# A change to a kernel

A Trainium2 kernel in raw Bass. Each change is traced through the code before it is run; then its result is given, and at the end why.

## The inputs

From the reference program:

~~~python
D_MODEL = 1024
BATCH = 1
SEQ = 1024
DEPTH = 2
DEC_BATCH = 8
DEC_SEQ = 1
PAST_LEN = 4096
PAGE_SIZE = 128
N_A_LAYERS = DEPTH // 2
N_B_LAYERS = DEPTH - N_A_LAYERS
HEAD_DIM = 64
A_GROUPS = ((128, 1), (512, 4), (2048, 16))
N_GROUPS = len(A_GROUPS)
A_HEADS = D_MODEL // (2 * HEAD_DIM)
B_HEADS = D_MODEL // HEAD_DIM
B_KV_HEADS = 2
B_WINDOW = 128
D_FF = 2816
CONV_W = 3
ROPE_THETA = 10000.0
EPS = 1e-6
BLOCK = 128
kernel_name = "yoco_dilated_swa_sink_convffn_step"
_drawn_inputs = setup_inputs
def setup_inputs(seed: int = 0) -> dict:
    key = jax.random.key(seed)
    ks = iter(jax.random.split(key, 40))
    def nrm(shape, scale):
        return scale * jax.random.normal(next(ks), shape, jnp.float32)
    def gain(shape):
        return 1.0 + 0.05 * jax.random.normal(next(ks), shape, jnp.float32)
    def a_cache(window):
        return nrm((N_A_LAYERS, DEC_BATCH, 2, min(window, PAST_LEN), A_HEADS, HEAD_DIM), 1.0)
    tap_bias = (jnp.arange(CONV_W) == CONV_W - 1).astype(jnp.float32)[None, :, None]
    return {
        "x_prompt": nrm((BATCH, SEQ, D_MODEL), 1.0),
        "x_sample": nrm((DEC_BATCH, DEC_SEQ, D_MODEL), 1.0),
        "cache_a_kv_w128": a_cache(A_GROUPS[0][0]),
        "cache_a_kv_w512": a_cache(A_GROUPS[1][0]),
        "cache_a_kv_w2048": a_cache(A_GROUPS[2][0]),
        "cache_b_kv": nrm((DEC_BATCH, 2, min(B_WINDOW, PAST_LEN), B_KV_HEADS, HEAD_DIM), 1.0),
        "state_ffn_conv": nrm((DEPTH, DEC_BATCH, CONV_W - 1, 2 * D_FF), 1.0),
        "attn_norm_g": gain((DEPTH, D_MODEL)),
        "ffn_norm_g": gain((DEPTH, D_MODEL)),
        "a_w_in": nrm((N_A_LAYERS, D_MODEL, 3 * N_GROUPS * A_HEADS * HEAD_DIM), D_MODEL ** -0.5),
        "a_q_norm_g": gain((N_A_LAYERS, N_GROUPS, HEAD_DIM)),
        "a_k_norm_g": gain((N_A_LAYERS, N_GROUPS, HEAD_DIM)),
        "a_w_out": nrm((N_A_LAYERS, A_HEADS * HEAD_DIM, D_MODEL), (A_HEADS * HEAD_DIM) ** -0.5),
        "b_kv_norm_g": gain((D_MODEL,)),
        "b_w_kv": nrm((D_MODEL, 2 * B_KV_HEADS * HEAD_DIM), D_MODEL ** -0.5),
        "b_k_norm_g": gain((HEAD_DIM,)),
        "b_w_q": nrm((N_B_LAYERS, D_MODEL, B_HEADS * HEAD_DIM), D_MODEL ** -0.5),
        "b_q_norm_g": gain((N_B_LAYERS, HEAD_DIM)),
        "b_sinks": nrm((N_B_LAYERS, B_HEADS), 1.0),
        "b_w_out": nrm((N_B_LAYERS, B_HEADS * HEAD_DIM, D_MODEL), (B_HEADS * HEAD_DIM) ** -0.5),
        "ffn_w_up": nrm((DEPTH, D_MODEL, 2 * D_FF), D_MODEL ** -0.5),
        "ffn_conv_w": nrm((DEPTH, CONV_W, 2 * D_FF), 0.3) + tap_bias,
        "ffn_conv_b": nrm((DEPTH, 2 * D_FF), 0.02),
        "ffn_w_down": nrm((DEPTH, D_FF, D_MODEL), D_FF ** -0.5),
    }
def setup_inputs(seed=0):
    import zlib
    import numpy as np
    out = dict(_drawn_inputs(seed))
    spreads = {}
    factors = {'a_q_norm_g': 7.068, 'b_q_norm_g': 8.0, 'b_sinks': 7.785}
    for name, (base, spread) in spreads.items():
        noise = np.random.default_rng([zlib.crc32(name.encode()), seed]).standard_normal(out[name].shape)
        drawn = base * np.exp(spread * noise) if base else spread * noise
        out[name] = __import__('jax').numpy.asarray(drawn.astype(out[name].dtype))
    for name, factor in factors.items():
        out[name] = (out[name] * factor).astype(out[name].dtype)
    return out
~~~

## The kernel

This version passes the check below. Parts that the changes do not touch are left out, as marked.

~~~python
from contextlib import ExitStack
import numpy as np
import concourse.bass as bass
from concourse import mybir
F32 = mybir.dt.float32
F32R = mybir.dt.float32r
BF16 = mybir.dt.bfloat16
ALU = mybir.AluOpType
ACT = mybir.ActivationFunctionType
AX_X = mybir.AxisListType.X
P = 128
D = 1024
KC = D // P
SEQ = 1024
NS = 8
T = SEQ + NS
NT = 3
TH = T // NT
# ... lines 19 to 23 left out
NG = len(GROUPS)
A_PAIRS = 4
B_CHUNKS = 8
EPS = 1e-6
SCALE = HD ** -0.5
# ... lines 29 to 31 left out
A_CHUNKS = 36
NTILE = SEQ // P
U_QKV = RING
U_AOUT = U_QKV + A_CHUNKS
U_FFN0 = U_AOUT + 8
FFN_TURNS = FC // 2
FFN_UNITS = 6 * FFN_TURNS
U_KV = U_FFN0 + FFN_UNITS
U_BQ = U_KV + 2
U_BOUT = U_BQ + B_CHUNKS
U_FFN1 = U_BOUT + 8
U_END = U_FFN1 + FFN_UNITS
# ... lines 44 to 49 left out
def shape_constants():
# ... lines 51 to 61 left out
    spread = [i % 16 * 8 + i // 16, i // 32 * 32 + i % 16 * 2 + i % 32 // 16]
    valid = []
    for q in (x[:, None] for x in spread):
# ... lines 65 to 67 left out
    for n, v in enumerate(valid):
# ... lines 69 to 82 left out
def build(nc, a, outs):
    with ExitStack() as ctx:
        def sb(name, shape, dt=F32):
            return ctx.enter_context(nc.sbuf_tensor(name, shape, dt))
        def sem(name):
            return ctx.enter_context(nc.semaphore(name))
        hT = sb("hT", [P, KC, T])
        xh = sb("xh", [P, KC, T], F32R)
        xl = sb("xl", [P, KC, T], F32R)
# ... lines 92 to 102 left out
        rinv = sb("rinv", [P, T])
        norm_g = sb("norm_g", [P, 5, KC])
        head_g = sb("head_g", [P, 46])
        eps = sb("eps", [P, 1])
# ... lines 107 to 116 left out
        ones = cst[:, C_ONES:C_ONES + P]
# ... lines 118 to 143 left out
        w_used = sem("w_used")
        n_sq = sem("n_sq")
        n_mm = sem("n_mm")
        n_stat = sem("n_stat")
        n_add = sem("n_add")
        n_x = sem("n_x")
        n_hi = sem("n_hi")
        n_lo = sem("n_lo")
        n_lo_odd = sem("n_lo_odd")
        third_full = sem("third_full")
        acc_evac = sem("acc_evac")
        sq_split = sem("sq_split")
        qg_split = sem("qg_split")
        aux_split = sem("aux_split")
        ssq_ready = sem("ssq_ready")
        rot_ready = sem("rot_ready")
        ln_done = sem("ln_done")
        r_ready = sem("r_ready")
        rot_used = sem("rot_used")
        qk_step = sem("qk_step")
        chunk_out = sem("chunk_out")
        stored = [sem(f"stored{i}") for i in range(2)]
        res_full = sem("res_full")
        h_added = sem("h_added")
        first_full = sem("first_full")
# ... lines 169 to 174 stand in the diff
        fhi_ready = sem("fhi_ready")
        flo_ready = sem("flo_ready")
        tail_turned = sem("tail_turned")
        tail_set = sem("tail_set")
        tail_out = sem("tail_out")
        y_turned = sem("y_turned")
        y_set = sem("y_set")
        y_out = [sem(f"y_out{i}") for i in range(2)]
        copied = sem("copied")
        chain = sem("chain")
        class Dilated:
            def __init__(self):
                self.k_in = [sem(f"a_k_in{i}") for i in range(3)]
                self.q_in = [sem(f"a_q_in{i}") for i in range(2)]
                self.v_in = [sem(f"a_v_in{i}") for i in range(2)]
# ... lines 190 to 236 left out
        class Sample:
            def __init__(self, p, slots):
# ... lines 239 to 252 left out
                self.spread = sem(f"{p}_spread")
# ... lines 254 to 256 left out
        ZA, ZB = Sample("sa", 4), Sample("sb", 2)
# ... lines 258 to 267 left out
        def split_hi(act, u0, m=0, i=0):
            slot, u, use = unit_at(u0, m, i)
            act.wait_ge(w_landed[slot], 16 * use)
            act.wait_ge(w_used, u - RING + 1)
            act.copy(w_hi[:, slot, :], w_raw[:, slot, :]).then_inc(hi_ready, 1)
        def split_ahead(act, u0, m=0, i=0):
            if m or u0 + 2 < U_END:
                split_hi(act, u0 + 2, m, i)
        def split_lo(pool, u0, m=0, i=0):
            slot, u, _ = unit_at(u0, m, i)
            pool.wait_ge(hi_ready, u + 1)
            pool.tensor_tensor(w_lo[:, slot, :], w_raw[:, slot, :], w_hi[:, slot, :].bitcast(F32),
                               ALU.subtract).then_inc(lo_ready, 1)
        def units_pool(pool, u0, u1):
            loops = (u1 - u0) // RING
            if loops:
                with pool.Fori(0, loops) as i:
                    for e in range(RING):
                        split_lo(pool, u0 + e, RING, i)
            for u in range(u0 + RING * loops, u1):
                split_lo(pool, u)
        def product(pe, out, whi, wlo, ahi, alo, first, last):
            pe.matmul(out, whi, ahi, start=first, stop=False)
            pe.matmul(out, whi, alo, start=False, stop=False)
            return pe.matmul(out, wlo, ahi, start=False, stop=last)
# ... lines 293 to 305 stand in the diff
            return acc[:, 3 * (n % 2):3 * (n % 2) + 3, 0:TH]
        def wcols(w, c, width=P):
            return w.rearrange("(k p) (c n) -> p k c n", p=P, n=width)[:, :, c, :]
        w_in = a["a_w_in"].rearrange("l k n -> (l k) n")
        w_aout = a["a_w_out"].rearrange("l k n -> (l k) n")
        w_q = a["b_w_q"].rearrange("l k n -> (l k) n")
        w_bout = a["b_w_out"].rearrange("l k n -> (l k) n")
        XS = 4
        x_stage = carve(*[1024] * XS)
        y_stage = x_stage[0:2]
        conv_stage = carve(7 * T, 512, 512, 1024, 1024)[1:]
        cw_stage, st_stage = conv_stage[0:2], conv_stage[2:4]
        xp = a["x_prompt"].rearrange("b s d -> (b s) d")
        xsm = a["x_sample"].rearrange("b s d -> (b s) d")
        def rows_in_sp(sp):
# ... lines 321 to 332 left out
        def gains_sp(sp):
            gains = [a["attn_norm_g"][0], a["ffn_norm_g"][0], a["b_kv_norm_g"], a["attn_norm_g"][1],
                     a["ffn_norm_g"][1]]
            for n, g in enumerate(gains):
# ... lines 337 to 401 left out
        def rows_in_dve(v):
            v.memset(head_rows, 1.0).then_inc(gain_rows_set, 1)
            for n in range(NTILE + 1):
                v.wait_ge(x_turned, n + 1)
                rows = P if n < NTILE else NS
                for b in range(2):
                    v.tensor_copy(hT[:, 4 * b:4 * b + 4, P * n:P * n + rows],
# ... lines 409 to 412 left out
            v.tensor_copy(norm_g[:].rearrange("p n k -> p (n k)"), aux[:, 1, 64:64 + 5 * KC]).then_inc(gains_set, 1)
# ... lines 414 to 422 left out
        def consts_dve(v):
            v.memset(eps[:], EPS).then_inc(const_set, 1)
# ... lines 425 to 433 left out
            v.tensor_scalar(neg_sink[:], neg_sink[:], -1.0, None, ALU.mult).then_inc(const_set, 1)
            v.wait_ge(gains_set, 2)
            v.tensor_scalar(sink_col[:], sink_col[:], 1.0 / SCALE, None, ALU.mult).then_inc(const_set, 1)
# ... lines 437 to 439 left out
        def wait_normed(eng, n, k):
            eng.wait_ge((n_lo, n_lo_odd)[k % 2], KC // 2 * n + k // 2 + 1)
        def norm_lo(eng, n, k):
            eng.wait_ge(n_hi, 8 * n + k + 1)
            eng.tensor_tensor(xl[:, k, :], xf_n[k % XF], xh[:, k, :].bitcast(F32), ALU.subtract) \
                .then_inc((n_lo, n_lo_odd)[k % 2], 1)
        def norm_pool(pool, n):
            for k in range(1, KC, 2):
                norm_lo(pool, n, k)
        sq_n0, sq_n1, sq_sum = carve(7000, T, T, T)[1:]
        sq_n = [sq_n0, sq_n1]
        STAT = {0: 0, 1: 1, 2: 2, 4: 3}
        def square_act(act, n, k, ready):
            ready(act)
            if k > 1:
                act.wait_ge(n_add, 7 * STAT[n] + k - 2)
            act.activation(sq_sum if k == 0 else sq_n[k % 2], hT[:, k, :], ACT.Square).then_inc(n_sq, 1)
        def square_dve(v, n, k):
            v.wait_ge(n_sq, 8 * STAT[n] + k + 1)
            if k:
                v.wait_ge(n_add, 7 * STAT[n] + k - 1)
                v.tensor_tensor(sq_sum, sq_sum, sq_n[k % 2], ALU.add).then_inc(n_add, 1)
# ... lines 462 to 477 stand in the diff
                v.wait_ge(n_stat, 2 * STAT[n] + 2)
            for k in range(KC):
                if k >= XF:
                    wait_normed(v, n, k - XF)
                v.scalar_tensor_tensor(xf_n[k % XF], hT[:, k, :], norm_g[:, n, k:k + 1], rinv[:],
                                       ALU.mult, ALU.mult).then_inc(n_x, 1)
                if k % 2:
                    norm_lo(v, n, k - 1)
        CONV_AT = 27
        FIRST_SPLIT = 29
        CH = 2
        CH_B = CH + A_CHUNKS
        Q_B = 24
        qg, sq_p, rr, ob0, ob1, t1b, t2b, lnb = carve(T, T, T, T, T, 2 * TH, 2 * TH, 2 * TH)
        outb = [ob0, ob1]
        sq_hi, qg_hi, sq_lo, qg_lo = f_hi[:, 0, :], f_hi[:, 1, :], f_lo[:, 0, :], f_lo[:, 1, :]
        def third(x, t):
            return x[:, TH * t:TH * t + TH]
        def counts_pe(pe):
            pe.sem_inc(w_used, RING)
# ... lines 498 to 501 left out
        def proj_normed(pe, c, u0, n):
            pe.wait_ge(lo_ready, u0 + 1)
            pe.wait_ge(acc_evac, 3 * c - 3)
            for t, mm in enumerate(normed_product(pe, u0 % RING, n)):
                mm.then_inc(w_used if t == NT - 1 else third_full, 1)
        def proj_main(pe, c, k, u0, m, i, t):
# ... lines 508 to 513 left out
            for j in range(KC):
                mm = product(pe, acc_set(k)[:, t, :], w1[:, j, :], w2[:, j, :], third(xh[:, j, :], t),
                             third(xl[:, j, :], t), j == 0, j == KC - 1)
            mm.then_inc(w_used if t == NT - 1 else third_full, 1)
        def proj_aux(pe, c, q, t):
            for bank, m, hi, lo, n, used, ready in (
# ... lines 520 to 523 left out
                pe.matmul(aux[:, bank, 0:TH], m, third(hi, t), start=True, stop=False)
                pe.matmul(aux[:, bank, 0:TH], m, third(lo, t), start=False, stop=True) \
                    .then_inc(ready, 1)
        def proj_evac(act, c, k, u0, m, i, t, gain):
# ... lines 528 to 530 left out
            else:
                act.wait_ge(w_used, u + 1)
            act.wait_ge(chunk_out, 3 * c + t - 2)
            if gain is not None:
                act.activation(third(sq_p, t), acc_set(k)[:, t, :], ACT.Square)
                act.activation(third(qg, t), acc_set(k)[:, t, :], ACT.Copy, scale=gain).then_inc(acc_evac, 1)
                act.wait_ge(acc_evac, 3 * c + t + 1)
                act.copy(third(sq_hi, t), third(sq_p, t)).then_inc(sq_split, 1)
            else:
                act.copy(third(qg, t), acc_set(k)[:, t, :]).then_inc(acc_evac, 1)
        def proj_stat(act, q, t):
# ... lines 542 to 544 left out
            act.activation(s, aux[:, 0, 0:TH], ACT.Ln, bias=eps[:], scale=1.0 / HD).then_inc(ln_done, 1)
            act.wait_ge(ln_done, 3 * q + t + 1)
            act.activation(third(rr, t), s, ACT.Exp, scale=-0.5).then_inc(r_ready, 1)
        def proj_split(v, c, q, t):
# ... lines 549 to 552 left out
            v.tensor_tensor(third(qg_lo, t), third(qg, t), third(qg_hi, t).bitcast(F32), ALU.subtract) \
                .then_inc(aux_split, 1)
            v.wait_ge(sq_split, n + 1)
            v.tensor_tensor(third(sq_lo, t), third(sq_p, t), third(sq_hi, t).bitcast(F32), ALU.subtract) \
                .then_inc(aux_split, 1)
        def proj_dve(v, c, k, q, t):
# ... lines 559 to 567 left out
            v.tensor_tensor(s1, third(qg, t), third(rope[:, 0, :], t), ALU.mult).then_inc(qk_step, 1)
            v.wait_ge(rot_ready, 3 * q + t + 1)
            v.tensor_tensor(s2, aux[:, 1, 0:TH], third(rope[:, 1, :], t), ALU.mult).then_inc(rot_used, 1)
# ... lines 571 to 575 left out
            v.tensor_tensor(third(outb[k], t), s1, third(rr, t), ALU.mult).then_inc(chunk_out, 1)
# ... lines 577 to 644 left out
        def proj_b_pe(pe):
            norm_pe(pe, 2)
            proj_normed(pe, CH_B, U_KV, 2)
            for t in range(NT):
                proj_main(pe, CH_B + 1, 1, U_KV + 1, 0, 0, t)
# ... lines 650 to 657 left out
        def proj_b_act(act):
            split_ahead(act, U_KV)
            for t in range(NT):
                proj_evac(act, CH_B, 0, U_KV, 0, 0, t, head_g[:, 36:37])
            split_ahead(act, U_KV + 1)
            for t in range(NT):
                proj_stat(act, Q_B, t)
                proj_evac(act, CH_B + 1, 1, U_KV + 1, 0, 0, t, None)
            act.wait_ge(w_used, U_BQ)
# ... lines 667 to 675 left out
        def proj_b_dve(v):
# ... lines 677 to 683 left out
            norm_dve(v, 3)
# ... lines 685 to 692 left out
        def proj_b_sp(sp):
            for n in range(2 + B_CHUNKS):
                if n + 3 < 2 + B_CHUNKS:
                    load(sp, wcols(w_q, n + 1), U_KV + n + 3)
                else:
                    load(sp, wcols(w_bout, n + 3 - 2 - B_CHUNKS), U_KV + n + 3)
                store_chunk(sp, CH_B + n, n % 2, scratch[A_CHUNKS + n])
        ADDED = {"a": 0, 0: KC, "b": KC + KC * FFN_TURNS, 1: 2 * KC + KC * FFN_TURNS}
        def out_main(pe, n, banks, u0, half, kcs, parts, done):
# ... lines 702 to 705 left out
            for t in parts:
                for j in range(kcs):
                    mm = product(pe, banks[:, t - parts[0], :], w1[:, j, P * half:P * half + P],
                                 w2[:, j, P * half:P * half + P], third(xh[:, j, :], t), third(xl[:, j, :], t),
                                 j == 0, j == kcs - 1)
            mm.then_inc(done, 1)
        def add_to_h(v, n, k):
            v.tensor_tensor(thirds(hT[:, n, :]), thirds(hT[:, n, :]), acc_set(k), ALU.add).then_inc(h_added, 1)
        PIECES = 2 * KC
        def aout_first_pe(pe, n):
# ... lines 716 to 719 left out
            out_main(pe, n // 2, acc[:, 4 + n % 2:5 + n % 2, 0:TH], U_AOUT + n // 4, n // 2 % 2, 4, (n % 2,),
                     w_used if n % 4 == 3 else first_full)
        def aout_first_dve(v, n):
            if n % 4 == 3:
                v.wait_ge(w_used, U_AOUT + n // 4 + 1)
            else:
                v.wait_ge(first_full, 3 * (n // 4) + n % 4 + 1)
            h = third(hT[:, n // 2, :], n % 2)
            v.tensor_tensor(h, h, acc[:, 4 + n % 2, 0:TH], ALU.add).then_inc(first_added, 1)
        def aout_pe(pe):
            pe.wait_ge(ZA.fin, 1)
            for n in range(KC):
                if n >= 2:
                    pe.wait_ge(h_added, n - 1)
                out_main(pe, n, acc_set(n)[:, 2:3, :], U_AOUT + 4 + n // 2, n % 2, 4, (2,),
                         w_used if n % 2 else res_full)
        def aout_act(act):
            for n in range(3, 8):
                split_ahead(act, U_AOUT + n)
                if n >= 4:
# ... lines 740 to 747 stand in the diff
                    v.wait_ge(res_full, n // 2 + 1)
                else:
                    v.wait_ge(w_used, U_AOUT + 4 + n // 2 + 1)
                h = third(hT[:, n, :], 2)
# ... lines 752 to 758 stand in the diff
            for n in range(KC):
                if n >= 2:
                    pe.wait_ge(h_added, ADDED["b"] + n - 1)
                out_main(pe, n, acc_set(n), U_BOUT + n, 0, KC, (0, 1, 2), w_used)
        def bout_act(act):
            for n in range(KC):
# ... lines 765 to 778 stand in the diff
        u_ext, c_out = [ug, uv], [cg, cv]
        UPS = 4 * FFN_TURNS
        CONV_STEPS = 4
        TURN_STEPS = 4 * CONV_STEPS
        LAST = FFN_TURNS - 1
        class Turn:
            def __init__(self, l, i, last):
                self.l, self.i, self.last = l, i, last
                self.m = 0 if last else 6
                self.off = 6 * i if last else 0
                self.ii = 0 if last else i
                self.unit0 = [U_FFN0, U_FFN1][l]
                self.up = UPS * l + 4 * i
                self.added = ADDED[l] + KC * i
                self.res = 4 + 7 * FFN_TURNS * l + 7 * i
                self.f = 2 * FFN_TURNS * l + 2 * i
# ... lines 795 to 804 left out
        def up_pe(pe, unit, k):
# ... lines 806 to 809 left out
            for t in range(NT):
                for j in range(KC):
                    mm = product(pe, acc_set(k)[:, t, :], w1[:, j, :], w2[:, j, :], third(xh[:, j, :], t),
                                 third(xl[:, j, :], t), j == 0, j == KC - 1)
            mm.then_inc(w_used, 1)
        def ffn_turn_pe(pe, z):
            pe.wait_ge(h_added, z.added - 1)
            up_pe(pe, z.unit(1), 1)
            pe.wait_ge(h_added, z.added)
# ... lines 819 to 828 left out
            def down(n, e, t):
                s = slots[e]
                return product(pe, acc_set(k0 + n)[:, t, :], w_hi[:, s, P * n:P * n + P],
# ... lines 832 to 837 left out
                for t in range(NT):
                    down(n, 0, t)
            pe.wait_ge(flo_ready, z.f + 2)
            for n in range(KC):
                if n >= 2:
                    pe.wait_ge(h_added, z.added + n - 1)
                elif not z.last:
                    pe.wait_ge(up_evac, z.up + n + 4)
                for t in range(NT):
                    if n >= early:
                        m0 = down(n, 0, t)
                    m1 = down(n, 1, t)
                if n < KC - 1:
                    m1.then_inc(res_full, 1)
                else:
# ... lines 853 to 863 stand in the diff
            for s in range(5):
                mm = pe.transpose(aux[0:4 * FC, s // 4, P * (s % 4):P * (s % 4) + P],
                                  u_tail[:, 2 * s:2 * s + 2, :].rearrange("p a c -> p (a c)"), ident)
            mm.then_inc(tail_turned, 1)
        def up_evac_act(act, z, o, which, k):
            act.wait_ge(w_used, z.no(o) + 1)
            act.wait_ge(conv_out, z.up + o - 1)
            act.copy(thirds(u_ext[which][:, 2:U1]), acc_set(k)).then_inc(up_evac, 1)
        def gate_act(act, z, e):
            act.wait_ge(conv_out, z.up + 2 * e + 1)
            act.wait_ge(f_raw, z.f + e)
            act.activation(ebuf, cg, ACT.Silu).then_inc(e_ready, 1)
            act.wait_ge(f_raw, z.f + e + 1)
            act.wait_ge(w_used, z.no(1))
            act.copy(f_hi[:, e, :], fbuf).then_inc(fhi_ready, 1)
        def ffn_turn_act(act, z):
# ... lines 880 to 892 left out
            if z.last and z.l == 0:
                for k in range(KC):
                    square_act(act, 2, k, lambda e: e.wait_ge(h_added, ADDED["b"] - KC + k + 1))
            split_ahead(act, *z.unit(z.d0 + 1))
        def ffn_act(act, l):
            norm_act(act, 1 + 3 * l)
            act.preload_act_table_set("silu_and_others")
            u0 = [U_FFN0, U_FFN1][l]
            split_ahead(act, u0)
            act.wait_ge(w_used, u0 + 1)
            act.copy(thirds(u_ext[GATE][:, 2:U1]), acc_set(0)).then_inc(up_evac, 1)
            turns(act, l, ffn_turn_act)
            if l == 0:
                act.preload_act_table_set("natural_log_exp_and_others")
        def conv_dve(v, l, n, which, ch, s, products):
            u, c = u_ext[which], c_out[which]
            w = [cw[:, l, t, bass.ds(ch, 1)] for t in range(4)]
            state = [st_T[:, l, :, bass.ds(ch + 2 * FC * t, 1)] for t in range(2)]
# ... lines 911 to 916 stand in the diff
            v.scalar_tensor_tensor(c[:, 0:SEQ], u[:, 1:SEQ + 1], w[1], c[:, 0:SEQ], ALU.mult, ALU.add) \
                .then_inc(conv_step, 1)
            v.scalar_tensor_tensor(cs, state[1], w[1], cs, ALU.mult, ALU.add).then_inc(conv_step, 1)
            v.wait_ge(conv_step, s + 2)
            v.scalar_tensor_tensor(c[:, 0:SEQ], u[:, 0:SEQ], w[0], c[:, 0:SEQ], ALU.mult, ALU.add) \
                .then_inc(conv_step, 1)
            v.wait_ge(conv_step, s + 3)
            v.scalar_tensor_tensor(cs, state[0], w[0], cs, ALU.mult, ALU.add).then_inc(conv_out, 1)
        def gated_dve(v, z, e):
            v.wait_ge(conv_out, z.up + 2 * e + 2)
            v.wait_ge(e_ready, z.f + e + 1)
            v.wait_ge(flo_ready, z.f + e)
            v.tensor_tensor(fbuf, cv, ebuf, ALU.mult).then_inc(f_raw, 1)
            v.wait_ge(fhi_ready, z.f + e + 1)
            v.tensor_tensor(f_lo[:, e, :], fbuf, f_hi[:, e, :].bitcast(F32), ALU.subtract).then_inc(flo_ready, 1)
        def ffn_turn_dve(v, z):
# ... lines 933 to 936 left out
            conv_dve(v, l, z.up + 2, GATE, g + 1, s, z.f + 1)
            conv_dve(v, l, z.up + 3, VAL, FC + g + 1, s + CONV_STEPS, z.f + 1)
            gated_dve(v, z, 1)
            s += 2 * CONV_STEPS
            k0 = 0 if z.last else 1
            for n in range(KC):
                if n < KC - 1:
                    v.wait_ge(res_full, z.res + n + 1)
                else:
                    v.wait_ge(w_used, z.no(z.d0 + 1) + 1)
                add_to_h(v, n, k0 + n)
                if z.last and l == 0 and n:
                    square_dve(v, 2, n - 1)
            if not z.last:
                conv_dve(v, l, z.up + 4, GATE, g + 2, s, z.f + 2)
# ... lines 952 to 963 stand in the diff
            v.wait_ge(tail_out, 16 * TAILS * l)
            v.tensor_copy(tail_sb[0:4 * FC, 0:512], aux[0:4 * FC, 0, :]).then_inc(tail_set, 1)
            v.tensor_copy(tail_sb[0:4 * FC, 512:640], aux[0:4 * FC, 1, 0:P]).then_inc(tail_set, 1)
        TAILS = 1 + NS
        up_w = [a["ffn_w_up"][l] for l in range(2)]
        def down_unit(l, c):
            return a["ffn_w_down"][l].rearrange("(c p) (k n) -> c p k n", p=P, k=1)[c]
        CACHE_PIECES = (A_PAIRS, B_CHUNKS, 2 * FFN_TURNS + 1)
        ROW = 8 * HD
        caches = [a["cache_a_kv_w128"], a["cache_a_kv_w512"], a["cache_a_kv_w2048"]]
        out_caches = [outs["a_w128_sample"], outs["a_w512_sample"], outs["a_w2048_sample"]]
        def copy_piece(sp, g, n):
            kept, pieces = (GROUPS[g][0] - 1) * ROW, CACHE_PIECES[g]
            src = caches[g][0].rearrange("s x w h d -> (s x) (w h d)")[:, ROW:]
            dst = out_caches[g][0].rearrange("s x w h d -> (s x) (w h d)")[:, 0:kept]
# ... lines 979 to 990 left out
        def ffn_sp(sp, l):
            load(sp, wcols(up_w[l], 0), [U_FFN0, U_FFN1][l])
# ... lines 993 to 1002 left out
        STEPS_A = NG * NS // 2
# ... lines 1004 to 1009 left out
        s_qh, s_ql = [x[0:NS, 4:6, :].rearrange("p k t -> p (k t)")[:, 0:NG * CROW] for x in (xh, xl)]
        s_sel = xh[0:NS, 6, 0:NS * P].rearrange("p (s n) -> p s n", n=P)
# ... lines 1012 to 1029 left out
        a_og = [rope[:, 0, 0:SEQ], rope[:, 1, 0:SEQ], rinv[:, 0:SEQ]]
        k_stage = [w_raw[:, 1, 0:512], w_raw[:, 1, 512:1024]]
        assert U_AOUT % RING == 0
# ... lines 1033 to 1108 left out
        def rows_a(x, what):
# ... lines 1110 to 1114 left out
            return xh[:, r, 0:SEQ], xl[:, r, 0:SEQ]
# ... lines 1116 to 1154 left out
        def attn_a_loads(sp, x, what):
            if what == "q":
                if x > 1:
                    sp.wait_ge(DA.kq_lo, 2 * x)
                else:
                    sp.wait_ge(lo_ready, U_AOUT)
                sp.dma_start(raw_a(x, "q"), rows_in_scratch(0, x)).then_inc(DA.q_in[1], 16)
                return
            if x == 1:
                sp.wait_ge(lo_ready, U_AOUT + 1)
            elif x == 2:
                sp.wait_ge(w_used, U_AOUT)
# ... lines 1167 to 1170 left out
        def attn_a_sp(sp):
            outs_g = [outs["a_w128_prompt"], outs["a_w512_prompt"], outs["a_w2048_prompt"]]
            for k in range(-AHEAD, A_STEPS):
# ... lines 1174 to 1179 left out
                for x in range(1, A_GRP):
                    if k == (first_a(x - 1) + 2 if x > 1 else -3):
                        if x > 1:
                            wait_job(sp, ("v", x - 1, 1))
                        else:
                            sp.wait_ge(w_used, U_AOUT)
# ... lines 1186 to 1233 left out
        def scores_a_pe(pe, u):
# ... lines 1235 to 1242 left out
            for _, _, qc, kc, c, w in tiles_a(u):
                for n, (q, key) in enumerate(((qh, kh), (ql, kh), (qh, kl))):
# ... lines 1245 to 1324 left out
        def sample_rows_dve(v_, g):
# ... lines 1326 to 1331 left out
            v_.tensor_tensor(s_ql[:, q], bank_a(("sq", g))[0:NS, :], s_qh[:, q].bitcast(F32), ALU.subtract) \
# ... lines 1333 to 1356 left out
        def mask_a_dve(v_, u, e):
# ... lines 1358 to 1368 left out
            for _, t, _, _, c, w in tiles[per * e:per * e + per]:
                m0 = 4 * P if g == 2 else 2 * P * g + 2 * P - w
                mask = masks[:, m0:m0 + w]
                for h in range(2):
                    v_.tensor_tensor_reduce(a_s[:, u % 3, h, c:c + w], acc[:, 2 * (u % 2) + h, c:c + w], mask,
                                            scale=-SCALE, scalar=top[:], op0=ALU.add, op1=ALU.min,
# ... lines 1375 to 1417 left out
        def shares_pool(pool, i):
# ... lines 1419 to 1422 left out
            pool.tensor_tensor(a_e, n, a_min.unsqueeze(1).to_broadcast([16, NG, P]), ALU.subtract) \
                .then_inc(DA.w_step, 1)
        def shares_act(act, i):
            act.wait_ge(DA.w_step, 7 * i + 3)
            act.activation(a_e, a_e, ACT.Exp, scale=-1.0).then_inc(DA.w_exp, 1)
        def sums_pool(pool, i):
            d, s = a_st[:, :, 1, :], 7 * i + 3
            pool.wait_ge(DA.w_exp, 3 * i + 1)
            pool.tensor_tensor(d, d, a_e, ALU.mult).then_inc(DA.w_step, 1)
# ... lines 1432 to 1435 left out
        def sums_act(act, i):
            act.wait_ge(DA.w_step, 7 * i + 6)
            act.activation(a_min, a_min, ACT.Ln).then_inc(DA.w_exp, 1)
            act.wait_ge(DA.w_exp, 3 * i + 2)
            act.activation(a_min, a_min, ACT.Exp, scale=-1.0).then_inc(DA.w_exp, 1)
        def weights_pool(pool, i):
            pool.wait_ge(DA.w_exp, 3 * i + 3)
            pool.tensor_tensor(a_e, a_e, a_min.unsqueeze(1).to_broadcast([16, NG, P]), ALU.mult).then_inc(DA.w_step, 1)
        def weigh_dve(v_, i, g):
            for half in range(2):
# ... lines 1446 to 1451 left out
                v_.tensor_tensor(a_og[g][:, cols] if g else a_mix[:, cols], a_og[g][:, cols],
                                 bank_a(("w", i, g, half)), ALU.mult).then_inc(DA.out_dve, 1)
        def key_rows_dve(v_, n):
# ... lines 1455 to 1459 left out
            else:
                v_.wait_ge(lo_ready, U_AOUT + 2)
# ... lines 1462 to 1487 left out
        def split_a_act(act, x, what):
# ... lines 1489 to 1492 left out
            elif x:
                act.wait_ge(w_used, U_AOUT)
# ... lines 1495 to 1497 left out
        def split_a_lo(pool, x, what):
            hi, lo = rows_a(x, what)
            pool.wait_ge(DA.kq_hi, 2 * x + (what == "q") + 1)
            for to, of, h in zip(views_a(x, what, lo, True), views_a(x, what, raw_a(x, what), False),
                                 views_a(x, what, hi, True)):
                ins = pool.tensor_tensor(to, of, h.bitcast(F32), ALU.subtract)
            ins.then_inc(DA.kq_lo, 1)
        def exps_a_act(act, u, e):
# ... lines 1506 to 1509 left out
            for n in range(per * e, per * e + per):
                _, t, _, _, c, w = tiles[n]
                for h in range(2):
                    act.wait_ge(DA.masked, masked_to(u - 1) + 2 * n + h + 1)
                    y = a_s[:, u % 3, h, c:c + w]
                    act.activation(y, y, ACT.Exp, bias=stat_col(i, g, 0, h, t), scale=-1.0,
# ... lines 1516 to 1521 left out
        def mixed_act(act, i, half):
            cols = slice(HALF * half, HALF * half + HALF)
            act.wait_ge(DA.mixed, 4 * i + 2 + half + 1)
            act.copy(xh[:, i, cols], a_mix[:, cols]).then_inc(DA.o_hi, 1)
# ... lines 1526 to 1551 left out
        def attn_a_pool(pool):
            for k in range(-AHEAD, A_STEPS):
# ... lines 1554 to 1572 left out
                if 0 <= i < A_PAIRS and r == 9:
                    for half in range(2):
                        cols = slice(HALF * half, HALF * half + HALF)
                        pool.wait_ge(DA.o_hi, 2 * i + half + 1)
                        pool.tensor_tensor(xl[:, i, cols], a_mix[:, cols], xh[:, i, cols].bitcast(F32),
                                           ALU.subtract).then_inc(DA.o_lo, 1)
# ... lines 1579 to 1589 left out
        def attn_b_sp(sp):
            sp.wait_ge(w_used, U_BQ + B_CHUNKS)
# ... lines 1592 to 1596 left out
            def queries(c):
                sp.dma_start(xl[:, c, 0:SEQ].bitcast(F32), scratch[A_CHUNKS + 2 + c, :, 0:SEQ]) \
# ... lines 1599 to 1611 left out
        def kq_split(what, c):
            if what == "k":
                return f_hi[:, c, 0:SEQ], f_lo[:, c, 0:SEQ]
            return xh[:, c, 0:SEQ], xl[:, c, 0:SEQ]
# ... lines 1616 to 1620 left out
        def split_b_lo(v, n):
            hi, lo = kq_split(*split_order()[n])
            v.wait_ge(WB.kq_hi, n + 1)
            v.tensor_tensor(lo, lo.bitcast(F32), hi.bitcast(F32), ALU.subtract).then_inc(WB.kq_lo, 1)
# ... lines 1625 to 1630 left out
        def scores_b_pe(pe, u):
# ... lines 1632 to 1638 left out
            for e in range(2):
                t = 2 * v + e
                cols = key_cols(t)
                for n, (q, key) in enumerate(((xh, f_hi), (xl, f_hi), (xh, f_lo))):
# ... lines 1643 to 1693 left out
        def mask_b_dve(v_, u):
# ... lines 1695 to 1700 left out
            for e in range(2):
# ... lines 1702 to 1704 left out
                for h in range(2):
                    mask = masks[:, 5 * P + cols.start:5 * P + cols.stop]
                    v_.tensor_tensor_reduce(b_s[:, v, e, h, cols],
                                            acc[:, 2 * (u % 2) + h, 2 * P * e + cols.start:2 * P * e + 2 * P], mask,
                                            scale=-SCALE, scalar=neg_sink[:, 2 * c + h:2 * c + h + 1],
                                            op0=ALU.add, op1=ALU.min, accum_out=b_negm[:, v, e, h:h + 1]) \
                        .then_inc(WB.masked, 1)
        def attn_b_dve(v_):
# ... lines 1713 to 1724 left out
            for k in range(UNITS_B + 5):
# ... lines 1726 to 1734 left out
                if 0 <= k - 4 < UNITS_B and (k - 4) % 2:
                    c, b = divmod((k - 4) // 2, 2)
                    v_.wait_ge(WB.o_hi, 2 * c + b + 1)
                    v_.tensor_tensor(xl[:, c, 512 * b:512 * b + 512], aux[:, b, :],
                                     xh[:, c, 512 * b:512 * b + 512].bitcast(F32), ALU.subtract).then_inc(WB.o_lo, 1)
                if 0 <= k - 2 < UNITS_B and k % 2:
                    probs_out(v_, v_.tensor_copy, k - 2, 1, WB.pt_second_dve)
        def scale_b(eng, u, e, h, done):
            x = b_s[:, u % 4, e, h, key_cols(2 * (u % 4) + e)]
            eng.tensor_scalar(x, x, b_rec[:, u % 4, e, h:h + 1], None, ALU.mult).then_inc(done, 1)
# ... lines 1745 to 1758 left out
        def attn_b_act(act):
            split_b_act(act, 0)
            split_b_act(act, 1)
            for k in range(UNITS_B + 5):
                if 0 <= k - 4 < UNITS_B and (k - 4) % 2:
                    c, b = divmod((k - 4) // 2, 2)
                    act.wait_ge(WB.pv, 8 * c + 4 * b + 4)
                    act.copy(xh[:, c, 512 * b:512 * b + 512], aux[:, b, :]).then_inc(WB.o_hi, 1)
                for e in range(2):
                    if k < UNITS_B:
                        c, v, kv = unit_b(k)
                        c0 = key_cols(2 * v + e).start
                        for h in range(2):
                            act.wait_ge(WB.masked, 5 * k + 2 * e + h + 2)
                            x = b_s[:, v, e, h, c0:2 * P + 1]
                            act.activation(x, x, ACT.Exp, bias=b_negm[:, v, e, h:h + 1], scale=-1.0,
# ... lines 1775 to 1790 left out
        def cache_rows_sp(sp, n):
            w, (g, s2) = n // STEPS_A, divmod(n % STEPS_A, NS // 2)
            m = n - RS
            if 0 <= m < STEPS_A:
                sp.wait_ge(ZA.multiplied, m + 1)
            elif m >= 0:
                sp.wait_ge(ZA.pe, m - STEPS_A + 1)
            src = caches[g][0, 2 * s2:2 * s2 + 2, w].rearrange("s (n d) h e -> n d s (h e)", d=GROUPS[g][1])
            sp.dma_start(s_ring[n % RS], src[:, 0]).then_inc(ZA.cache[n % RS], 16)
        def sample_a_sp(sp):
# ... lines 1801 to 1805 left out
            for n in (2, 3, 4):
                load(sp, wcols(w_aout, n % 4, 2 * P), U_AOUT + n)
# ... lines 1808 to 1810 left out
            for n in range(RS, 2 * STEPS_A):
# ... lines 1812 to 1817 left out
        def spread_pe(pe, n):
# ... lines 1819 to 1829 left out
            mm.then_inc(ZA.spread, 1)
        def sample_first_pe(pe):
# ... lines 1832 to 1836 left out
            for g in range(NG):
                for h in range(2):
                    pe.matmul(aux[32 * h:32 * h + 32, 1, g:g + 1],
                              s_prod[HD * h:HD * h + HD, 32 * g:32 * g + 32], ones[HD * h:HD * h + HD, 0:1],
                              start=True, stop=True)
        def sample_a_pe(pe):
            for n in range(STEPS_A):
# ... lines 1844 to 1847 left out
                b = n - (STEPS_A - 2 * NG)
# ... lines 1849 to 1854 left out
            pe.wait_ge(ZA.summed, STEPS_A)
# ... lines 1856 to 1864 left out
            for n in range(STEPS_A):
                g, s2 = divmod(n, NS // 2)
                r = STEPS_A + n
# ... lines 1868 to 1894 left out
        def sample_first_dve(v):
            v.wait_ge(DA.scored, A_UNITS)
            v.tensor_copy(s_sel, ident[0:NS, 0:NS].unsqueeze(2).to_broadcast([NS, NS, P])).then_inc(ZA.prep, 1)
            v.tensor_tensor(s_prod.rearrange("p (c s) -> p c s", s=NS), s_cols[:, 0:12, :], s_cols[:, 12:24, :],
                            ALU.mult).then_inc(ZA.prep, 1)
# ... lines 1900 to 1903 left out
        def sample_steps_dve(v, n0, n1):
            for n in range(n0, n1):
                v.wait_ge(ZA.cache[n % RS], 16 * (n // RS + 1))
                v.wait_ge(ZA.spread, n + 1)
                if n >= 2:
                    v.wait_ge(ZA.summed, n - 1)
                v.tensor_tensor(s_mul[n % 2].rearrange("p (a n) -> p a n", a=2), s_ring[n % RS],
                                acc[:, 2 * n % 4:2 * n % 4 + 2, :], ALU.mult).then_inc(ZA.multiplied, 1)
# ... lines 1912 to 1915 left out
        def sample_a_dve(v):
            sample_steps_dve(v, 2, STEPS_A)
            v.wait_ge(DA.o_lo, 2 * A_PAIRS)
            head_sums(v, STEPS_A - 1)
# ... lines 1920 to 1925 left out
            v.tensor_scalar(s_red[0:64, 1:2], s_red[0:64, 0:1], -SCALE, None, ALU.mult).then_inc(ZA.step, 1)
# ... lines 1927 to 1929 left out
            v.tensor_scalar(s_all[0:64, :], s_all[0:64, :], s_red[0:64, 3:4], None, ALU.mult).then_inc(ZA.step, 1)
            v.wait_ge(ZA.step, 6)
            for g in range(NG):
                ins = v.tensor_scalar(s_dg[0:64, 64 * g:64 * g + 64], ident[0:64, 0:64],
                                      s_all[0:64, 384 + g:385 + g], None, ALU.mult)
# ... lines 1935 to 1941 left out
            v.wait_ge(ZA.pe, STEPS_A + 1)
# ... lines 1943 to 1948 left out
            v.tensor_tensor(xl[:, 0:4, SEQ:T], s_of.rearrange("p (c s) -> p c s", s=NS),
                            xh[:, 0:4, SEQ:T].bitcast(F32), ALU.subtract).then_inc(ZA.fin, 1)
        def sample_a_act(act):
            split_ahead(act, U_AOUT)
            act.wait_ge(DA.o_lo, 2 * A_PAIRS)
            for b in range(2 * NG):
                if b == 0:
                    split_ahead(act, U_AOUT + 1)
                act.wait_ge(ZA.moved, b + 1)
                act.copy(s_kvn[0:NS, CROW * b:CROW * b + CROW], aux[0:NS, 0, :]).then_inc(ZA.kept, 1)
            split_ahead(act, U_AOUT + 2)
            act.wait_ge(ZA.step, 4)
            act.activation(s_all[0:64, :], s_all[0:64, :], ACT.Exp, bias=s_red[0:64, 1:2], scale=SCALE,
                           accum_out=s_red[0:64, 2:3]).then_inc(ZA.act, 1)
            act.wait_ge(ZA.step, 12)
            act.copy(xh[:, 0:4, SEQ:T], s_of.rearrange("p (c s) -> p c s", s=NS)).then_inc(ZA.act, 1)
# ... lines 1965 to 1972 left out
        def sample_b_sp(sp):
# ... lines 1974 to 1977 left out
            for w, x in enumerate((b_k, b_v)):
# ... lines 1979 to 1986 left out
        def sample_b_pe(pe):
# ... lines 1988 to 2000 left out
            pe.matmul(aux[:, 1, 0:1], b_prod, ones[:, 0:1], start=True, stop=True)
# ... lines 2002 to 2018 left out
        def sample_b_dve(v):
# ... lines 2020 to 2027 left out
            v.tensor_tensor(b_prod.rearrange("p (h s) -> p h s", s=NS), b_qb,
                            b_cols[:, 0, :].unsqueeze(1).to_broadcast([P, NH, NS]), ALU.mult).then_inc(ZB.prep, 1)
# ... lines 2030 to 2047 left out
            v.tensor_scalar(b_red[:, 1:2], b_red[:, 0:1], -SCALE, None, ALU.mult).then_inc(ZB.step, 1)
# ... lines 2049 to 2051 left out
            v.tensor_scalar(b_all, b_all, b_red[:, 3:4], None, ALU.mult).then_inc(ZB.step, 1)
            v.wait_ge(ZB.step, 9)
            v.tensor_scalar(b_dg, ident, b_all[:, P:P + 1], None, ALU.mult).then_inc(ZB.step, 1)
# ... lines 2055 to 2065 left out
            v.tensor_tensor(xl[:, :, SEQ:T], b_of, xh[:, :, SEQ:T].bitcast(F32), ALU.subtract).then_inc(ZB.fin, 1)
        def sample_b_act(act):
            act.wait_ge(ZB.step, 7)
            act.activation(b_all, b_all, ACT.Exp, bias=b_red[:, 1:2], scale=SCALE,
                           accum_out=b_red[:, 2:3]).then_inc(ZB.act, 1)
            act.wait_ge(ZB.step, 16)
            act.copy(xh[:, :, SEQ:T], b_of).then_inc(ZB.act, 1)
        yp = outs["y_prompt"].rearrange("b s d -> (b s) d")
        ys = outs["y_sample"].rearrange("b s d -> (b s) d")
        def rows_out_pe(pe):
            pe.wait_ge(h_added, ADDED[1] + KC * FFN_TURNS)
            for n in range(NTILE + 1):
# ... lines 2078 to 2080 left out
                for c in range(KC):
                    mm = pe.transpose(acc[0:rows, (2 * n + c // 4) % 6, P * (c % 4):P * (c % 4) + P],
                                      hT[:, c, P * n:P * n + rows], ident)
# ... lines 2084 to 2109 left out
        def _(sp):
# ... lines 2111 to 2117 left out
            for n in range(5, 8):
                load(sp, wcols(w_aout, n % 4, 2 * P), U_AOUT + n)
            ffn_sp(sp, 0)
            for n in range(3):
                load(sp, wcols([a["b_w_kv"], a["b_w_kv"], w_q][n], [0, 1, 0][n]), U_KV + n)
# ... lines 2123 to 2128 left out
            for n in range(3, KC):
                load(sp, wcols(w_bout, n), U_BOUT + n)
# ... lines 2131 to 2135 left out
            sp.wait_ge(y_out[1], 16 * 4)
            sp.wait_ge(tail_out, 16 * TAILS * 2)
            sp.wait_ge(ZA.out, 16 * 6)
            sp.wait_ge(ZB.out, 16 * 4)
            for x in range(2):
                sp.wait_ge(DA.k_out[x], 16 * 2 * A_PAIRS)
                sp.wait_ge(DA.v_out[x], 16 * 13 * A_PAIRS // 2)
            sp.wait_ge(copied, 16 * COPIES)
        @block.gpsimd
        def _(pool):
            pool.sem_inc(lo_ready, RING)
            units_pool(pool, U_QKV, U_QKV + 2)
            norm_pool(pool, 0)
            units_pool(pool, U_QKV + 2, U_QKV + FIRST_SPLIT + 2)
            split_a_lo(pool, 0, "k")
# ... lines 2151 to 2167 stand in the diff
            counts_act(act)
            split_hi(act, U_QKV)
            split_hi(act, U_QKV + 1)
            act.wait_ge(const_set, CONSTS_SET)
            for k in range(KC):
                square_act(act, 0, k, lambda e: e.wait_ge(h_set, 2 * (NTILE + 1)))
            norm_act(act, 0)
            proj_a_act(act)
            attn_a_act(act)
            sample_a_act(act)
            aout_act(act)
            ffn_act(act, 0)
            norm_act(act, 2)
            act.wait_ge(tail_out, 16 * TAILS)
            proj_b_act(act)
# ... lines 2183 to 2187 left out
        def _(v):
# ... lines 2189 to 2191 left out
            for k in range(KC):
                square_dve(v, 0, k)
            norm_dve(v, 0)
# ... lines 2195 to 2201 left out
            norm_dve(v, 2)
# ... lines 2203 to 2211 left out
        def _(pe):
# ... lines 2213 to 2215 left out
            norm_pe(pe, 0)
# ... lines 2217 to 2234 left out
OUTPUTS = [
    ("y_prompt", (1, SEQ, D)), ("y_sample", (NS, 1, D)),
# ... lines 2237 to 2257 left out
~~~

## The check

Each version is built for the chip and then run in the instruction-level simulator with its race detector on. The run must end, and the outputs must be finite and agree with the reference within bounds. A version can fail by a data race, a semaphore race, a deadlock, NaN or inf, wrong values, a read of memory that it has not written, or a refusal by the build. The simulator fills memory that was never written with NaN and refuses most reads of bytes that still belong to an earlier tile.

## Change 1, to the kernel above

~~~diff
--- before.py
+++ after.py
@@ -169,6 +169,7 @@
         first_added = sem("first_added")
         up_evac = sem("up_evac")
         conv_step = sem("conv_step")
+        u_scaled = sem("u_scaled")
         conv_out = sem("conv_out")
         e_ready = sem("e_ready")
         f_raw = sem("f_raw")
@@ -293,13 +294,34 @@
         def normed_product(pe, slot, n):
             w1 = w_hi[:, slot, :].rearrange("p (k n) -> p k n", n=P)
             w2 = w_lo[:, slot, :].rearrange("p (k n) -> p k n", n=P)
-            for j in range(KC):
-                wait_normed(pe, n, j)
+            for e, j in enumerate(split_rows(n)):
+                wait_normed(pe, n, e)
+                if e == STAT_AT and n in LATE:
+                    norm_pe(pe, n)
                 for t in range(NT):
                     mm = product(pe, acc_set(0)[:, t, :], w1[:, j, :], w2[:, j, :],
-                                 xh[:, j, TH * t:TH * t + TH], xl[:, j, TH * t:TH * t + TH], j == 0, j == KC - 1)
-                    if j == KC - 1:
+                                 xh[:, j, TH * t:TH * t + TH], xl[:, j, TH * t:TH * t + TH], e == 0, e == KC - 1)
+                    if e == KC - 1:
                         yield mm
+        LATE, STAT_AT = (1, 4), 6
+        def split_rows(n):
+            return [4, 5, 6, 7, 0, 1, 2, 3] if n == 1 else range(KC)
+        def split_hi_act(act, n, e):
+            k = split_rows(n)[e]
+            if n == 1:
+                act.wait_ge(h_added, k + 1)
+                act.wait_ge(ZA.spread, STEPS_A)
+                if k < 4:
+                    act.wait_ge(w_used, U_FFN0)
+            else:
+                act.wait_ge(w_used, U_FFN1)
+                act.wait_ge(h_added, ADDED["b"] + k + 1)
+            act.activation(xh[:, k, :], hT[:, k, :], ACT.Copy, scale=norm_g[:, n, k:k + 1]).then_inc(n_hi, 1)
+        def split_lo_dve(v, n, e):
+            k = split_rows(n)[e]
+            v.wait_ge(n_hi, 8 * n + e + 1)
+            v.scalar_tensor_tensor(xl[:, k, :], hT[:, k, :], norm_g[:, n, k:k + 1], xh[:, k, :].bitcast(F32),
+                                   ALU.mult, ALU.subtract).then_inc((n_lo, n_lo_odd)[e % 2], 1)
         def thirds(x):
             return x.rearrange("p (t n) -> p t n", n=TH)
         def acc_set(n):
@@ -462,16 +484,16 @@
         def norm_act(act, n):
             if n in STAT:
                 act.wait_ge(n_mm, STAT[n] + 1)
-                act.activation(thirds(rinv[:]), acc_set(0), ACT.Ln, bias=eps[:], scale=1.0 / D).then_inc(n_stat, 1)
+                act.activation(thirds(rinv[:]), acc_set(n in LATE), ACT.Ln, bias=eps[:], scale=1.0 / D).then_inc(n_stat, 1)
                 act.wait_ge(n_stat, 2 * STAT[n] + 1)
                 act.activation(rinv[:], rinv[:], ACT.Exp, scale=-0.5).then_inc(n_stat, 1)
-            for k in range(KC):
+            for k in range(KC if n not in LATE else 0):
                 act.wait_ge(n_x, 8 * n + k + 1)
                 act.copy(xh[:, k, :], xf_n[k % XF]).then_inc(n_hi, 1)
         def norm_pe(pe, n):
             pe.wait_ge(n_add, 7 * STAT[n] + 7)
             for t in range(NT):
-                mm = pe.matmul(acc_set(0)[:, t, :], ones, sq_sum[:, TH * t:TH * t + TH], start=True, stop=True)
+                mm = pe.matmul(acc_set(n in LATE)[:, t, :], ones, sq_sum[:, TH * t:TH * t + TH], start=True, stop=True)
             mm.then_inc(n_mm, 1)
         def norm_dve(v, n):
             if n in STAT:
@@ -740,8 +762,15 @@
                     for k in (2 * n - 10, 2 * n - 9):
                         if k >= 0:
                             square_act(act, 1, k, lambda e: e.wait_ge(h_added, k + 1))
-            for k in (KC - 2, KC - 1):
-                square_act(act, 1, k, lambda e: e.wait_ge(h_added, k + 1))
+                    if n == 7:
+                        split_hi_act(act, 1, 0)
+                        split_hi_act(act, 1, 1)
+            split_hi_act(act, 1, 2)
+            square_act(act, 1, KC - 2, lambda e: e.wait_ge(h_added, KC - 1))
+            for e in range(3, KC):
+                split_hi_act(act, 1, e)
+                if e == 4:
+                    square_act(act, 1, KC - 1, lambda e: e.wait_ge(h_added, KC))
         def aout_dve(v):
             for n in range(KC):
                 if n % 2 == 0:
@@ -752,7 +781,12 @@
                 v.tensor_tensor(h, h, acc_set(n)[:, 2, :], ALU.add).then_inc(h_added, 1)
                 if n:
                     square_dve(v, 1, n - 1)
-            square_dve(v, 1, KC - 1)
+                if n >= 6:
+                    split_lo_dve(v, 1, n - 6)
+            for e in range(2, KC):
+                split_lo_dve(v, 1, e)
+                if e == 5:
+                    square_dve(v, 1, KC - 1)
         def bout_pe(pe):
             pe.wait_ge(WB.o_lo, 2 * B_CHUNKS)
             pe.wait_ge(ZB.fin, 1)
@@ -765,14 +799,20 @@
                 split_ahead(act, U_BOUT + n)
                 if n:
                     square_act(act, 4, n - 1, lambda e: e.wait_ge(h_added, ADDED["b"] + n))
-            square_act(act, 4, KC - 1, lambda e: e.wait_ge(h_added, ADDED["b"] + KC))
+            for e in range(KC):
+                split_hi_act(act, 4, e)
+                if e == 2:
+                    square_act(act, 4, KC - 1, lambda e: e.wait_ge(h_added, ADDED["b"] + KC))
         def bout_dve(v):
             for n in range(KC):
                 v.wait_ge(w_used, U_BOUT + n + 1)
                 add_to_h(v, n, n % 2)
                 if n:
                     square_dve(v, 4, n - 1)
-            square_dve(v, 4, KC - 1)
+            for e in range(KC):
+                split_lo_dve(v, 4, e)
+                if e == 3:
+                    square_dve(v, 4, KC - 1)
         U1 = T + 2
         ug, uv, cg, cv, ebuf, fbuf, tail_sb = carve(U1, U1, T, T, T, T, 640)
         GATE, VAL = 0, 1
@@ -853,11 +893,11 @@
                     m0.then_inc(w_used, 1)
                     m1.then_inc(w_used, 1)
         def ffn_pe(pe, l):
-            norm_pe(pe, 1 + 3 * l)
             u0 = [U_FFN0, U_FFN1][l]
             pe.wait_ge(lo_ready, u0 + 1)
             *_, mm = normed_product(pe, u0 % RING, 1 + 3 * l)
             mm.then_inc(w_used, 1)
+            pe.wait_ge(n_stat, 2 * STAT[1 + 3 * l] + 1)
             turns(pe, l, ffn_turn_pe)
             pe.wait_ge(conv_out, UPS * (l + 1))
             pe.wait_ge(tail_set, 2 * l)
@@ -911,6 +951,8 @@
             cs = c[:, SEQ:T].unsqueeze(2)
             v.wait_ge(up_evac, n + 1)
             v.wait_ge(f_raw, products)
+            v.tensor_tensor(u[:, 2:U1], u[:, 2:U1], rinv[:], ALU.mult).then_inc(u_scaled, 1)
+            v.wait_ge(u_scaled, n + 1)
             v.tensor_scalar(c[:, 0:T], u[:, 2:U1], w[2], w[3], ALU.mult, ALU.add).then_inc(conv_step, 1)
             v.tensor_copy(u_tail[:, :, bass.ds(ch, 1)], u[:, SEQ:U1].unsqueeze(2))
             v.wait_ge(conv_step, s + 1)
@@ -952,12 +994,10 @@
             elif l == 0:
                 square_dve(v, 2, KC - 1)
         def ffn_dve(v, l):
-            norm_dve(v, 1 + 3 * l)
-            for k in (KC - 2, KC - 1):
-                wait_normed(v, 1 + 3 * l, k)
             for n in range(2):
                 v.memset(u_ext[n][:, 0:2], 0.0).then_inc(chain, 1)
             v.wait_ge(chain, 2 * (l + 1))
+            v.wait_ge(n_stat, 2 * STAT[1 + 3 * l] + 2)
             conv_dve(v, l, UPS * l, GATE, 0, TURN_STEPS * FFN_TURNS * l, 2 * FFN_TURNS * l)
             turns(v, l, ffn_turn_dve)
             v.wait_ge(tail_turned, l + 1)
@@ -2151,17 +2191,13 @@
             split_a_lo(pool, 0, "q")
             units_pool(pool, U_QKV + FIRST_SPLIT + 2, U_AOUT + 2)
             attn_a_pool(pool)
-            units_pool(pool, U_AOUT + 2, U_FFN0 + 2)
-            norm_pool(pool, 1)
-            units_pool(pool, U_FFN0 + 2, U_KV + 2)
+            units_pool(pool, U_AOUT + 2, U_KV + 2)
             norm_pool(pool, 2)
             units_pool(pool, U_KV + 2, U_BQ + 2)
             norm_pool(pool, 3)
             units_pool(pool, U_BQ + 2, U_BOUT + 2)
             attn_b_pool(pool)
-            units_pool(pool, U_BOUT + 2, U_FFN1 + 2)
-            norm_pool(pool, 4)
-            units_pool(pool, U_FFN1 + 2, U_END)
+            units_pool(pool, U_BOUT + 2, U_END)
         @block.scalar
         def _(act):
             act.preload_act_table_set("natural_log_exp_and_others")
~~~

### Trace

1. The hunks, in order.
   - Semaphore `u_scaled` is added.
   - `normed_product` now walks `split_rows(n)` and calls `norm_pe` in the middle of the product at `e == 6` for n in (1, 4). New `split_hi_act` and `split_lo_dve` write `xh[:, k, :]` and `xl[:, k, :]` from `hT` and `norm_g`, and count on `n_hi`, `n_lo` and `n_lo_odd`.
   - `norm_act` and `norm_pe` use `acc_set(1)` for the late norms, and `norm_act` skips its copy loop for them.
   - `aout_act`, `aout_dve`, `bout_act` and `bout_dve` interleave the splits with the squares.
   - `ffn_pe` drops its leading `norm_pe` and waits on `n_stat` before `turns`.
   - `conv_dve` multiplies `u[:, 2:U1]` by `rinv`.
   - `ffn_dve` loses `norm_dve(v, 1 + 3 * l)` and two `wait_normed` calls, and gains a wait on `n_stat`.
   - The Pool program loses `norm_pool(pool, 1)` and `norm_pool(pool, 4)`.

2. Algebra. The old operand was h·g·rinv. The new one is h·g, with rinv (one value per token, in the free dimension) multiplied into `u` after the product. A per-token factor commutes with the matmul, and `ones` as the stationary operand puts the sum on every partition, so `rinv[:]` fits `u[:, 2:U1]`, both [P, 1032]. The hi part is h·g written to F32R, and the lo part is `(hT * g) - xh`. The values agree.

3. PSUM banks of the mid-product statistic. `acc_set(0)` is banks 0 to 2 and holds the open accumulation; `acc_set(1)` is banks 3 to 5. Does `start=True` on the statistic destroy the open group? The Trainium skill's PSUM page says that the first matmul of a group clears bits only in the bank it writes, so banks 3 to 5 leave 0 to 2 alone. The last earlier readers of banks 3 to 5 are on DVE, the adds among them. `norm_pe` waits `n_add` at 7·1+7 = 14, reached by `square_dve(v, 1, 7)`, which needs the ACT square gated by `h_added` at 8. Those reads are over. The next writer is `up_pe(..., 1)`, behind `pe.wait_ge(n_stat, 2 * STAT[...] + 1)`, the count of the Ln that reads the banks. Closed.

4. Start of the product in bank 2. The last aout read there is the DVE add for n=6. PE at e=0 waits `n_lo >= 4*1+0+1 = 5`. That increment comes from `split_lo_dve(v, 1, 0)`, placed after the n=6 add on DVE, which the PSUM page calls a strict FIFO. For l=1 the splits follow the whole bout loop. Closed.

5. Operand rows. Can `split_hi_act` overwrite rows that aout still reads? Aout reads rows 0 to 3 (`kcs` = 4). Its order is 4,5,6,7,0,1,2,3, and k < 4 waits `w_used >= U_FFN0`, the count after the last aout unit. Rows 4 to 7 held attention and sample operands; `h_added >= 5` follows the `ZA.fin` wait in `aout_pe`, and `ZA.spread` is waited too. For n=4, `w_used >= U_FFN1` covers all of bout. `xl` writes follow `n_hi`. Closed.

6. Order inside aout for deadlock. ACT: squares 4 and 5, splits 0 and 1, split 2, square 6, split 3, split 4, square 7, splits 5 to 7. DVE: n=6 add, sum 5, lo 0; n=7 add, sum 6, lo 1; then lo 2 to 5, sum 7, lo 6 and 7. Square 7 needs `n_add >= 7+7-2 = 12`, which is sum 5, already placed earlier. Sum 6 needs square 6, which needs only `h_added >= 7` and sum 4. Sum 7 needs square 7, before ACT split 5; lo 5 needs ACT split 5, whose gates are `h_added`, `ZA.spread` and `w_used`. PE at e=6 waits `n_lo >= 4+3+1 = 8`, which is lo 6, then `n_add >= 14`. No cycle here.

7. Counts of `n_hi`, `n_lo`, `n_lo_odd` for n=1. They go from 8, 4, 4 after norm 0 to 16, 8, 8. `split_lo_dve` waits 8·1+e+1 = 9 to 16. These match, so removing the Pool halves is consistent with DVE now doing odd e.

8. `conv_dve`. The scale waits `up_evac >= n+1`, and the next instruction waits `u_scaled >= n+1`. The index n advances by one per call, the same index that `conv_out` uses, so the first call reaches 1 and waits 1. ACT does not refill `u` before `conv_out`. `rinv` is complete by `n_stat >= 2*STAT+2`. The zero columns 0 and 1 are not scaled. Closed. The memset of `u_ext` comes earlier than before; which earlier data lay in that carved space is in lines left out.

9. What went with the removed `norm_dve`? It holds the only printed increment of `n_x`: `v.scalar_tensor_tensor(xf_n[k % XF], ...).then_inc(n_x, 1)`, eight per call. Formerly calls for 0, 1, 2, 3, 4 made 8, 16, 24, 32, 40. Now only 0, 2 and 3 run. Does the reader's count follow? `norm_act` still has `act.wait_ge(n_x, 8 * n + k + 1)`. For n=0: waits 1 to 8, met. For n=1 the loop is `range(0)`, no wait and no increment. For n=2, k=0: the wait is 8·2+0+1 = 17, while `n_x` stands at 8.

10. Could DVE bring `n_x` to 17 anyway? In `norm_dve(v, 2)`, k=0 makes 9 and k=1 makes 10; then `norm_lo(v, 2, 0)` waits `n_hi >= 8*2+0+1 = 17`. `n_hi` stands at 16 and its next increment is the ACT copy behind the `n_x >= 17` wait. If a smaller `XF` stops DVE sooner, at `wait_normed`, the count is lower still. Even all eight steps would give only 16. ACT waits on DVE and DVE on ACT.

11. Could a left-out line add to `n_x`? The earlier version's five calls of eight match the waits 8n+k+1 exactly, and the diff inserts no increment of `n_x` elsewhere. An unseen extra increment would have let norm 2's copies start before their `xf_n` rows were written. The mismatch therefore stands. Pool stops as well: `norm_pool(pool, 2)` waits `n_hi >= 18`. PE then stops in `proj_normed(pe, CH_B, U_KV, 2)`, which needs `n_lo >= 9`.

12. Weighing. The first FFN layer runs through with its banks, rows and counts ordered by the lines above. The one weak spot before it is the carved space under the earlier memset, whose owners are not printed. The `n_x` shortfall is met at norm 2 on every schedule. The forecast is a hang between ACT at `n_x >= 17` and DVE at `n_hi >= 17`.

Verdict before the run: it deadlocks (chance of passing: 3 in 100).

### Result

The version deadlocked.

~~~text
DeadlockException: Deadlock detected!
simulate(): machine quiescent with 68 timeline(s) still parked — deadlock:
  core 0 I-1161: parked on SemWait { wait: SyncWait { sync_type: semaphore, id: 127, ant_name: Some("n_hi"), wait_mode: sem_ge_imm, wait_value: Some(18), wait_reg: None }, receive_overhead_ns: 35 }
  core 0 I-13849: parked on SemWait { wait: SyncWait { sync_type: semaphore, id: 128, ant_name: Some("n_lo"), wait_mode: sem_ge_imm, wait_value: Some(9), wait_reg: None }, receive_overhead_ns: 29 }
[cut]
~~~

## Trying a fix

Steps 9 and 10 found it: `n_x` stands at 8 while norm 2 waits for 17. In the cut message, `n_hi` 18 is Pool's `norm_lo(pool, 2, 1)` and `n_lo` 9 PE's `wait_normed(pe, 2, 0)`. The reader must count producing norms 0, 2, 3 as 0, 1, 2.

~~~diff
--- before.py
+++ after.py
@@ -489,5 +489,5 @@
                 act.activation(rinv[:], rinv[:], ACT.Exp, scale=-0.5).then_inc(n_stat, 1)
             for k in range(KC if n not in LATE else 0):
-                act.wait_ge(n_x, 8 * n + k + 1)
+                act.wait_ge(n_x, 8 * (n - (n > 1)) + k + 1)
                 act.copy(xh[:, k, :], xf_n[k % XF]).then_inc(n_hi, 1)
         def norm_pe(pe, n):
~~~

Norms 0, 2 and 3 now wait for 1 to 8, 9 to 16 and 17 to 24, exactly the eight increments each `norm_dve` call supplies. `n_hi`, `n_lo` and `n_lo_odd` keep their indices, since the late splits still count on them. The second layer has not yet run: the earlier `u_ext` memset over carved space is the main hidden risk, and an unprinted `n_x` reader a smaller one. A pass is likely. Chance of passing: 85 in 100.

The patched version passed the check.

The run confirms the cause: with only the `n_x` wait renumbered, both layers finish and the outputs agree. The patch cures the fault. Each copy again waits for its own row, nothing of the change is given up, and the printed code has no other wait on `n_x`. The call of `norm_act` for norm 3 is in lines left out; that it waits on the third set of eight is inferred from the printed `norm_dve(v, 3)` and `norm_pool(pool, 3)`. The memset that the forecast feared did no harm in the simulator; the patched version was not run on a chip.

## Why change 1 failed

The deciding rule is the code's own counting: a wait whose base is the plain index of the call times a fixed share, as in `8 * n`, holds only while every earlier index adds its full share. Before the change all five norms ran `norm_dve`, so `8 * n` was the true base. A chip would hang as well, since the hangs page of the Trainium skill gives an unsatisfiable semaphore wait as a usual cause; not run.

The trace in hindsight. The forecast named the right cause. Step 9 decided it, step 10 closed the way out through DVE, and step 11 derived the Pool and PE waits that the message then showed.

Step 8 left open which data lay under the earlier memset. The patch does not touch that memset, and the patched version's pass settles it as far as the simulator goes. Step 11's exclusion of an unseen increment was an inference, and the pass bears it out.

To carry over. When a change removes or adds increments of a counting semaphore, recount every remaining wait on that semaphore whose count takes in those increments, whether its value is a constant or computed from a call's index, including waits in later phases the change does not edit.
